# A change to a kernel

A Trainium2 kernel in Tile for eight cores. Each change is traced through the code before it is run; then its result is given, and at the end why.

## The inputs

From the reference program:

~~~python
D_MODEL = 1024
BATCH = 1
SEQ = 2048
DEPTH = 1
CHUNK = 64
SSD_HEADS = 16
SSD_HEAD_DIM = 64
SSD_INNER = SSD_HEADS * SSD_HEAD_DIM
SSD_GROUPS = 2
SSD_STATE = 128
SSD_CONV = 4
SSD_SCAN_CHUNK = CHUNK
CONV_DIM = SSD_INNER + 2 * SSD_GROUPS * SSD_STATE
SB_HEADS = 16
SB_HEAD_DIM = 64
SB_INNER = SB_HEADS * SB_HEAD_DIM
SB_BLOCK = 128
N_BRANCH = 2
IN_SIZES = (SSD_INNER, CONV_DIM, SSD_HEADS, SB_INNER, SB_INNER, SB_INNER, SB_INNER, N_BRANCH * D_MODEL)
IN_COLS = sum(IN_SIZES)
EPS = 1e-6
kernel_name = "hybrid_ssd_stickbreaking_gated_block"
_drawn_inputs = setup_float32
def setup_float32(seed: int = 0) -> dict:
    key = jax.random.key(0)
    ks = jax.random.split(key, 16)
    f32 = jnp.float32
    x = jax.random.normal(ks[0], (BATCH, SEQ, D_MODEL), f32)
    norm_pre = 1.0 + 0.05 * jax.random.normal(ks[1], (DEPTH, D_MODEL), f32)
    w_in = jax.random.normal(ks[2], (DEPTH, D_MODEL, IN_COLS), f32) * D_MODEL ** -0.5
    b_gate = 0.02 * jax.random.normal(ks[3], (DEPTH, N_BRANCH * D_MODEL), f32)
    conv_w = jax.random.normal(ks[4], (DEPTH, SSD_CONV, CONV_DIM), f32) * SSD_CONV ** -0.5
    conv_b = 0.02 * jax.random.normal(ks[5], (DEPTH, CONV_DIM), f32)
    u = jax.random.uniform(ks[6], (DEPTH, SSD_HEADS), f32)
    dt0 = jnp.exp(u * (math.log(0.1) - math.log(0.001)) + math.log(0.001))
    dt_bias = dt0 + jnp.log(-jnp.expm1(-dt0))
    a_log = jnp.log(jax.random.uniform(ks[7], (DEPTH, SSD_HEADS), f32, 1.0, 16.0))
    d_skip = 1.0 + 0.05 * jax.random.normal(ks[8], (DEPTH, SSD_HEADS), f32)
    ssd_norm = 1.0 + 0.05 * jax.random.normal(ks[9], (DEPTH, SSD_INNER), f32)
    w_ssd_proj = jax.random.normal(ks[10], (DEPTH, SSD_INNER, D_MODEL), f32) * SSD_INNER ** -0.5
    w_sb_proj = jax.random.normal(ks[11], (DEPTH, SB_INNER, D_MODEL), f32) * SB_INNER ** -0.5
    w_out = jax.random.normal(ks[12], (DEPTH, D_MODEL, D_MODEL), f32) * D_MODEL ** -0.5
    norm_post = 1.0 + 0.05 * jax.random.normal(ks[13], (DEPTH, D_MODEL), f32)
    return {"x": x, "norm_pre": norm_pre, "w_in": w_in, "b_gate": b_gate,
            "conv_w": conv_w, "conv_b": conv_b, "dt_bias": dt_bias, "a_log": a_log,
            "d_skip": d_skip, "ssd_norm": ssd_norm, "w_ssd_proj": w_ssd_proj,
            "w_sb_proj": w_sb_proj, "w_out": w_out, "norm_post": norm_post}
def setup_float32(seed=0):
    import zlib
    import numpy as np
    out = dict(_drawn_inputs(seed))
    spreads = {}
    factors = {'b_gate': 8.0, 'conv_b': 2.862, 'd_skip': 3.058}
    for name, (base, spread) in spreads.items():
        noise = np.random.default_rng([zlib.crc32(name.encode()), seed]).standard_normal(out[name].shape)
        drawn = base * np.exp(spread * noise) if base else spread * noise
        out[name] = __import__('jax').numpy.asarray(drawn.astype(out[name].dtype))
    for name, factor in factors.items():
        out[name] = (out[name] * factor).astype(out[name].dtype)
    return out
def setup_inputs():
    return {k: jnp.asarray(v).astype(jnp.bfloat16) for k, v in setup_float32(0).items()}
~~~

## The kernel

This version passes the check below. Parts that the changes do not touch are left out, as marked.

~~~python
import concourse.bass as bass
from concourse import mybir
from contextlib import ExitStack
F32 = mybir.dt.float32
BF = mybir.dt.bfloat16
FP16 = mybir.dt.float16
AF = mybir.ActivationFunctionType
OP = mybir.AluOpType
# ... lines 9 to 14 stand in the diff
class K:
    def __init__(self, tc, ins, outs, es):
        self.tc, self.nc, self.ins = tc, tc.nc, ins
        self.x = ins["x"][0]
        self.w_in = ins["w_in"][0].rearrange("(k p) n -> p k n", p=128)
        self.out = outs[0][0]
        self.const = es.enter_context(tc.sbuf_pool(name="const", bufs=1))
        self.wp = es.enter_context(tc.sbuf_pool(name="wp", bufs=1))
        self.act = es.enter_context(tc.sbuf_pool(name="act", bufs=1))
        self.work = es.enter_context(tc.sbuf_pool(name="work", bufs=1))
        self.ps_z = es.enter_context(tc.psum_pool(name="psz", bufs=4))
        self.ps_av = es.enter_context(tc.psum_pool(name="psav", bufs=2))
        self.ps_m = es.enter_context(tc.psum_pool(name="psm", bufs=2))
    def misc(self, name="m", dt=F32, n=512):
        return self.ps_m.tile([128, n], dt, name=name, tag="m")
    def run(self):
        nc = self.nc
# ... lines 32 to 81 stand in the diff
    def loads(self):
        nc, ins = self.nc, self.ins
        const, wp = self.const, self.wp
        pid = nc.sync.partition_id()
        self.pid = pid
        self.xo = [self.work.tile([128, 1024], BF, name=f"xo{i}", tag=f"hn{i}") for i in range(2)]
        self.xh = self.work.tile([6, 1024], BF, name="xh", tag="seg1")
        for hf in range(2):
            nc.sync.dma_start(out=self.xo[hf][:], in_=self.x[bass.ds(pid * 128 + hf * 1024, 128), :])
        for hf in range(2):
            off = (pid * 128 + 2045) % 2048 if hf == 0 else pid * 128 + 1021
            nc.sync.dma_start(out=self.xh[hf * 3:hf * 3 + 3, :], in_=self.x[bass.ds(off, 3), :])
        npre = const.tile([128, 8], BF, name="npre")
        nc.scalar.dma_start(out=npre[:], in_=ins["norm_pre"][0].rearrange("(k p) -> p k", p=128))
        self.npre = npre
        cwBC = const.tile([128, 4, 4], BF, name="cwBC")
        cbBC = const.tile([128, 4], BF, name="cbBC")
# ... lines 99 to 102 left out
        ones_f = const.tile([128, 128], F32, name="ones_f")
        nc.gpsimd.memset(ones_f[:], 1.0)
        self.ones_f = ones_f
        flags = const.tile([6, 8], F32, name="flags")
        nc.gpsimd.affine_select(out=flags[:], in_=ones_f[0:6, 0:8], pattern=[[4, 8]], compare_op=OP.is_gt,
                                fill=0.0, base=-2, channel_multiplier=1)
        self.hmask = const.tile([6, 1], F32, name="hmask")
        nc.sync.dma_start(out=self.hmask[:], in_=flags[:, bass.ds(pid, 1)])
        dtb = const.tile([128, 2], BF, name="dtb")
        alog = const.tile([128, 2], BF, name="alog")
        dsk = const.tile([128, 2], BF, name="dsk")
        for t, nm in ((alog, "a_log"), (dtb, "dt_bias"), (dsk, "d_skip")):
            nc.sync.dma_start(out=t[:], in_=ins[nm][:, bass.ds(pid * 2, 2)].to_broadcast([128, 2]))
        self.dtb, self.dsk, self.alog = dtb, dsk, alog
# ... lines 117 to 121 left out
        ones = const.tile([128, 128], BF, name="ones")
        nc.vector.tensor_copy(ones[:], ones_f[:])
        self.ones = ones
        def sel(name, dt, op, mult, step):
            t = const.tile([128, 128], dt, name=name)
            nc.gpsimd.affine_select(out=t[:], in_=ones_f[:], pattern=[[step, 128]], compare_op=op,
                                    fill=0.0, base=0, channel_multiplier=mult)
            return t
        self.ident = sel("ident", BF, OP.is_equal, 1, -1)
        epst = const.tile([128, 1], F32, name="epst")
        nc.vector.memset(epst[:], EPS)
        self.epst = epst
# ... lines 134 to 136 left out
        self.tri_ld = sel("tri_ld", BF, OP.is_ge, -1, 1)
# ... lines 138 to 151 left out
    def slab(self, name, off, t=None):
        if t is None:
            t = self.wp.tile([128, 8, 128], BF, name=name)
        self.nc.sync.dma_start(out=t[:, :, 0:128], in_=self.w_in[:, :, bass.ds(self.pid * 128 + off, 128)])
        return t
    def loads2(self):
        nc, ins, const, wp, pid = self.nc, self.ins, self.const, self.wp, self.pid
        wv = wp.tile([128, 8, 130], BF, name="wv")
        nc.vector.tensor_copy(wv[0:1, 0, 0:1], self.hown[0:1, 0, 0, 0:1])
        self.wv = self.slab("wv", 4624, wv)
        nc.sync.dma_start(out=wv[:, :, 128:130], in_=self.w_in[:, :, bass.ds(pid * 2 + 2560, 2)])
        self.wxs = self.slab("wxs", 1024)
        self.wz = self.slab("wz", 0)
        self.wzb = self.slab("wzb", 5648)
        cw = const.tile([128, 4], BF, name="cw")
        cbrow = const.tile([128, 128], BF, name="cbrow")
        nc.vector.memset(cbrow[:], 0.0)
        nc.sync.dma_start(out=cw[:], in_=ins["conv_w"][0].rearrange("t c -> c t")[bass.ds(pid * 128, 128), :])
        nc.sync.dma_start(out=cbrow[0:1, :], in_=ins["conv_b"][:, bass.ds(pid * 128, 128)])
        self.cbrow = cbrow
        cwf = self.cwf
        diag = const.tile([128, 4, 128], BF, name="diag")
        self.diag = diag
        nc.vector.tensor_copy(cwf[:, 0, :], cw[:])
        for t in range(4):
            nc.gpsimd.tensor_tensor(diag[:, t, :], self.ident[:], cwf[:, 0, t:t + 1].to_broadcast([128, 128]), OP.mult)
    def loads3(self):
        nc, ins, const, wp = self.nc, self.ins, self.const, self.wp
        wg = wp.tile([128, 4, 8, 512], BF, name="wg", tag="big")
        self.wg = wg
        nc.vector.tensor_copy(wg[0:1, 0, 0, 0:1], self.hown[0:1, 1, 0, 0:1])
        for i in range(4):
            nc.sync.dma_start(out=wg[:, i], in_=self.w_in[:, :, 6672 + i * 512: 6672 + (i + 1) * 512])
        bg = const.tile([128, 16], BF, name="bg")
        nc.sync.dma_start(out=bg[:], in_=ins["b_gate"][0].rearrange("(m p) -> p m", p=128))
        snorm = const.tile([128, 8], BF, name="snorm")
# ... lines 188 to 194 stand in the diff
        nc, work, act = self.nc, self.work, self.act
        nc.scalar.preload_act_table_set(T_EXP)
        hown = act.tile([128, 2, 8, 128], BF, name="hown", tag="hown")
        self.hown = hown
        self.hT = []
# ... lines 200 to 202 left out
        for hf in range(2):
            junk = work.tile([128, 1024], BF, name="junk", tag="junk")
            nc.scalar.activation(junk[:], self.xo[hf][:], AF.Square, accum_out=ss[:, hf:hf + 1])
            nc.scalar.activation(rs[:, hf:hf + 1], ss[:, hf:hf + 1], AF.Ln, bias=self.epst[:], scale=1.0 / 1024)
            nc.scalar.activation(rs[:, hf:hf + 1], rs[:, hf:hf + 1], AF.Exp, scale=-0.5)
            hn = self.xo[hf]
            nc.vector.tensor_scalar(hn[:], hn[:], rs[:, hf:hf + 1], None, OP.mult)
            pt = self.misc("pt", BF, 1024)
            for k in range(8):
                nc.tensor.transpose(pt[:, k * 128:(k + 1) * 128], hn[:, k * 128:(k + 1) * 128], self.ident[:])
            nc.vector.tensor_tensor(hown[:, hf], pt[:].rearrange("p (k r) -> p k r", k=8),
                                    self.npre[:].unsqueeze(2).to_broadcast([128, 8, 128]), OP.mult)
            ht = self.wp.tile([128, 8, 8, 128], BF, name=f"hT{hf}", tag=f"hT{hf}")
            self.hT.append(ht)
            self.allgather(ht[:].rearrange("p r k l -> p r (k l)"), hown[:, hf].rearrange("p k l -> p (k l)"), ht[:])
            if hf == 0:
# ... lines 219 to 222 left out
        junk = work.tile([128, 1024], BF, name="junk", tag="junk")
        nc.scalar.activation(junk[0:6, :], xh[:], AF.Square, accum_out=ss[0:6, 2:3])
        nc.scalar.activation(rs[0:6, 2:3], ss[0:6, 2:3], AF.Ln, bias=self.epst[0:6], scale=1.0 / 1024)
        nc.scalar.activation(rs[0:6, 2:3], rs[0:6, 2:3], AF.Exp, scale=-0.5)
        nc.scalar.activation(self.aneg[:], self.alog[:], AF.Exp)
        nc.vector.tensor_scalar(self.aneg[:], self.aneg[:], -1.0, None, OP.mult)
        hh = xh
        nc.vector.tensor_scalar(hh[:], xh[:], rs[0:6, 2:3], self.hmask[:], OP.mult, OP.mult)
        pt = self.misc("pth", BF, 1024)
        for k in range(8):
            nc.tensor.transpose(pt[:, k * 6:(k + 1) * 6], hh[:, k * 128:(k + 1) * 128], self.ident[0:6, 0:6])
        hal = act.tile([128, 8, 6], BF, name="hal")
        nc.vector.tensor_tensor(hal[:], pt[:, 0:48].rearrange("p (k r) -> p k r", k=8),
                                self.npre[:].unsqueeze(2).to_broadcast([128, 8, 6]), OP.mult)
        bcxa = work.tile([128, 4, 2, 131], BF, name="bcxa", tag="seg0")
        bcx = []
        for b in range(4):
            p = self.misc("pbc")
            for k in range(8):
                nc.tensor.matmul(p[:, 0:256].rearrange("p (h l) -> p h l", h=2), self.wBC[:, k, b * 128:(b + 1) * 128],
                                 hown[:, :, k, :], start=(k == 0), stop=(k == 7))
# ... lines 244 to 248 left out
            bcx.append(t)
        nc.scalar.preload_act_table_set(T_SILU)
        src = self.wp.tile([128, 8, 2, 256], BF, name="bcsrc", tag="wBC")
        for b in range(4):
            p = self.misc("pbcc")
# ... lines 254 to 257 left out
            nc.scalar.activation(src[:, 4 * g, w, :], p[:, 0:256], AF.Silu, bias=self.cbBC[:, b:b + 1])
            nc.gpsimd.tensor_copy(src[:, 4 * g + 1:4 * g + 4, w, :], src[:, 4 * g:4 * g + 1, w, :].to_broadcast([128, 3, 256]))
        self.BCT = act.tile([128, 8, 2, 256], BF, name="BCT")
        self.alltoall(self.BCT[:].rearrange("p r a b -> p r (a b)"), src[:].rearrange("p r a b -> p r (a b)"), self.BCT[:])
    def allgather(self, dst, src, whole):
        with self.tc.collective(replica_groups=GROUPS, shared_outs=[whole], sems=1) as cc:
            inc = cc.remote_dma_broadcast_einops(dst, src, remote_sem=cc.sems[0], repeat="R p f -> S p R f")
            cc.wait_inc(cc.sems[0], inc, acquire=[whole])
    def alltoall(self, dst, src, whole):
# ... lines 267 to 278 stand in the diff
                for k in range(8):
                    nc.tensor.matmul(pg[:, mm * 256:(mm + 1) * 256].rearrange("p (h l) -> p h l", h=2),
                                     self.wg[:, m // 4, k, (m % 4) * 128:(m % 4 + 1) * 128], self.hown[:, :, k, :],
# ... lines 282 to 288 stand in the diff
        self.w_ssd, self.w_sb = wpr[:, 0], wpr[:, 1]
# ... lines 290 to 298 stand in the diff
    def proj(self, w, c, name):
        nc = self.nc
        p = self.misc(name)
        for k in range(8):
# ... lines 303 to 309 stand in the diff
        def pk():
            p = self.proj(self.wk, c, "pk")
            t = act.tile([128, 512], BF, name=f"k{c}")
            nc.vector.tensor_copy(t[:], p[:])
            s["k"] = t
        def pq():
            p = self.proj(self.wq, c, "pq")
            for h in range(2):
                hs = slice(h * 64, (h + 1) * 64)
                nc.vector.tensor_copy(self.qp[c % 2][h][hs, :], p[hs, :])
        def pv(b2):
            if b2 == 0:
                s["v"] = act.tile([128, 4, 2, 65], BF, name=f"v{c}")
                nc.gpsimd.memset(s["v"][:, :, :, 64:65], -1.0)
                s["dtr"] = work.tile([128, 4, 2], F32, name="dtr", bufs=2)
            pv = self.misc("pv")
            for bb in range(2):
                r = (c % 2) * 4 + b2 * 2 + bb
                for k in range(8):
                    nc.tensor.matmul(pv[:, bb * 130:(bb + 1) * 130], self.hT[hf][:, r, k, :], self.wv[:, k, :],
                                     start=(k == 0), stop=(k == 7))
            pvv = pv[:, 0:260].rearrange("p (b n) -> p b n", b=2)
# ... lines 332 to 337 stand in the diff
            if c == 0:
                nc.gpsimd.memset(t[:, 0:3], 0.0)
            else:
                nc.gpsimd.tensor_copy(t[:, 0:3], self.st[c - 1]["xbc"][:, 512:515])
            nc.vector.tensor_copy(t[:, 3:515], p[:])
            s["xbc"] = t
        def conv():
            t = s["xbc"]
            p = self.misc("pxc")
            for b in range(4):
                sl = p[:, b * 128:(b + 1) * 128]
                for tt in range(4):
# ... lines 350 to 372 stand in the diff
                              start=start, stop=stop)
    def sp_stage(self, c):
        nc, work = self.nc, self.work
        s = self.st[c]
        dt = work.tile([128, 4, 2], F32, name="dt", bufs=2)
        nc.scalar.activation(dt[:], s["dtr"][:], AF.Softplus)
        s["dt"] = dt
        s["sp"] = {}
        for j in range(4 * c + 4):
            q0 = max(0, j - 4 * c)
            w = 512 - 128 * q0
# ... lines 384 to 400 stand in the diff
        nc, work = self.nc, self.work
        s = self.st[c]
        q0 = max(0, j - 4 * c)
        w = 512 - 128 * q0
        for h in range(2):
            z = self.ps_z.tile([128, 512], F32, name="zt", tag="z")
            self.z_mm(z, c, j, h, w, q0, True, False)
            nc.tensor.matmul(z[:, :w], self.ntri[:], s["sp"][j, h][:], start=False, stop=True)
            wt = work.tile([128, 512], BF, name="wt", bufs=4)
            nc.scalar.activation(wt[:, :w], z[:, :w], AF.Exp, scale=0.125)
            if j >= 4 * c:
                nc.gpsimd.affine_select(out=wt[:, 0:128], in_=wt[:, 0:128], pattern=[[1, 128]],
                                        compare_op=OP.is_gt, fill=0.0, base=0, channel_multiplier=-1)
# ... lines 414 to 419 stand in the diff
        n = 4 - q0
        for h in range(2):
            wt, acc = s["wt"].pop((j, h)), s["acc"][h]
            av = self.ps_av.tile([128, 4, 65], F32, name="av")
            for qb in range(q0, 4):
                nc.tensor.matmul(av[:, qb, :], wt[:, (qb - q0) * 128:(qb - q0 + 1) * 128],
                                 self.st[cj]["v"][:, jj, h, :], start=True, stop=True)
            if j == 0:
                nc.vector.tensor_copy(acc[:], av[:, :, 0:64])
            else:
                E = work.tile([128, 4], F32, name="E", bufs=4)
                nc.vector.tensor_scalar(E[:, q0:4], av[:, q0:4, 64], 1.0, None, OP.add)
                nc.gpsimd.tensor_tensor(acc[:, q0:4, :], acc[:, q0:4, :], E[:, q0:4].unsqueeze(2).to_broadcast([128, n, 64]), OP.mult)
                nc.vector.tensor_tensor(acc[:, q0:4, :], acc[:, q0:4, :], av[:, q0:4, 0:64], OP.add)
    def o_finish(self, c):
        nc, s = self.nc, self.st[c]
        obf = self.work.tile([128, 4, 128], BF, name="obf", bufs=1)
        for h in range(2):
            nc.vector.tensor_copy(obf[:, :, h * 64:(h + 1) * 64], s["acc"][h][:])
# ... lines 439 to 449 stand in the diff
        ahl = work.tile([128, 2, 4, 2], BF, name="ahl")
        nc.vector.tensor_copy(ahl[:, 0], adt[:])
        nc.vector.tensor_tensor(ahl[:, 1], adt[:], ahl[:, 0], OP.subtract)
        pa = self.misc("pa")
        for i in range(2):
            nc.tensor.matmul(pa[:, 0:8], self.tri_ld[:], ahl[:, i].rearrange("p a b -> p (a b)"), start=(i == 0), stop=(i == 1))
        for i in range(2):
            nc.tensor.matmul(pa[:, 8:16], self.ones[:], ahl[:, i].rearrange("p a b -> p (a b)"), start=(i == 0), stop=(i == 1))
        acs = work.tile([128, 2, 8], F32, name="acs")
# ... lines 459 to 481 stand in the diff
            nc.tensor.transpose(pb[:, b * 128:(b + 1) * 128], self.BCT[:, R, 0, hf * 128:(hf + 1) * 128], self.ident[:])
# ... lines 483 to 501 stand in the diff
        nc.scalar.activation(wst[:], wst[:], AF.Exp)
        dcy = work.tile([128, 4, 2, 128], BF, name="dcy", tag="dcy")
        for h in range(2):
            nc.scalar.activation(dcy[:, :, h, :], s["seg"][h][:], AF.Exp)
        eac = work.tile([128, 512], BF, name="eac")
        nc.scalar.activation(eac[:], s["bcs"][:], AF.Exp)
        nc.vector.tensor_tensor(wst[:], wst[:], dt[:].rearrange("p a b -> p (a b)"), OP.mult)
        nc.gpsimd.affine_select(out=dcy[:], in_=dcy[:], pattern=[[0, 8], [1, 128]], compare_op=OP.is_ge,
# ... lines 510 to 523 stand in the diff
        S_list = []
        for b in range(4):
            S_list.append(self.S_bf)
            if c == 3 and b == 3:
                break
            Sn = work.tile([128, 128], F32, name="Sn", bufs=2)
            Sb = work.tile([128, 128], BF, name="Sb", bufs=6)
            if self.S_prev is None:
                nc.vector.tensor_copy(Sn[:], pst[:, 0:128])
            else:
                for h in range(2):
                    nc.vector.scalar_tensor_tensor(Sn[:, h * 64:(h + 1) * 64], self.S_prev[:, h * 64:(h + 1) * 64],
                                                   dec[:, b * 2 + h:b * 2 + h + 1],
# ... lines 537 to 550 stand in the diff
            for h in range(2):
# ... lines 552 to 637 stand in the diff
        with tc.manual_schedule(engines={mybir.EngineType.Activation}):
            k.run()
~~~

## The check

Each version is built for the chip and then run in the instruction-level simulator with its race detector on. The run must end, and the outputs must be finite and agree with the reference within bounds. A version can fail by a data race, a semaphore race, a deadlock, NaN or inf, wrong values, a read of memory that it has not written, or a refusal by the build. The simulator fills memory that was never written with NaN and refuses most reads of bytes that still belong to an earlier tile. Tile gives a tile its slot at its first write; tiles of one tag take their slots in the order in which the code first writes them, while other ready work may be reordered; a deadlock over slots is found when the kernel is built. The race detector takes semaphore waits and drains, with what follows from them, as order. Queue order serves between TensorE's matmuls and transposes, except in the row-tile case below; on another engine it does not order a compute instruction's write after an earlier compute instruction's read, whatever the distance. It also counts as data races, when nothing orders them, two engines on one PSUM bank and 32-partition quadrant, reads included; two matmuls from different row tiles of one tiling mode into one bank and quadrant; and two Pool instructions in which different Q7 cores both read or both write the same 16 partitions, the cores being counted from each operand's start partition. A wait on an engine's compute instruction covers its earlier compute instructions. Most reads of SBUF or PSUM bytes last written under another tensor's name are refused, padding included.

## Change 1, to the kernel above

~~~diff
--- before.py
+++ after.py
@@ -9,6 +9,7 @@
 GROUPS = [list(range(8))]
 EPS = 1e-6
 T_SILU = "silu_and_others"
+T_TANH = "exp_and_others"
 T_EXP = "natural_log_exp_and_others"
 def input_shard_spec():
     return {}
@@ -32,50 +33,70 @@
         self.loads()
         self.prologue()
         self.st = [dict() for _ in range(4)]
-        self.g_h = [self.act.tile([128, 8, 128], BF, name=f"g{i}", tag=f"g{i}") for i in range(2)]
-        self.o_h = [self.act.tile([128, 8, 128], BF, name=f"o{i}", tag=f"o{i}") for i in range(2)]
         self.S_prev = self.S_bf = None
         self.ax, self.tl = {}, {}
-        self.fill = []
-        for f in self.proj_pieces(0):
+        self.gA = self.act.tile([128, 8, 128], BF, name="gA")
+        self.oA = self.act.tile([128, 8, 128], BF, name="oA")
+        kqv = [self.kqv_pieces(c) for c in range(4)]
+        xz = [self.xz_pieces(c) for c in range(4)]
+        gate = self.gate_pieces()
+        for f in kqv[0]:
             f()
         for c in range(4):
-            self.silu_stage(c)
+            n = 4 * c + 4
+            if c == 1:
+                ht, pid = self.hT[1], self.pid
+                for i in range(2):
+                    nc.sync.dma_start(out=self.hown[:, 1, :, i * 64:(i + 1) * 64],
+                                      in_=ht[:, bass.ds(pid // 2 + 4 * i, 1), :, bass.ds((pid % 2) * 64, 64)].rearrange("p a k l -> p (a k) l"))
             if c == 2:
                 self.load_wout()
+            fill = self.weave(xz[c], self.ssd_pre_steps(c))
+            if c == 1:
+                fill = self.weave(fill, gate[0:2])
+            if c == 2:
+                fill = self.weave(gate[6:8], fill)
+            self.set_fill(fill, n)
+            self.sp_stage(c)
+            self.pump(99)
+            if c == 2:
+                self.load_wtail()
+            fill = self.ssd_post_steps(c)
             if c < 3:
-                self.fill += self.proj_pieces(c + 1)
-            if c < 2:
-                g = self.gate_pieces(c)
-                self.fill = [f for p in zip(self.fill, g) for f in p] + self.fill[len(g):] + g[len(self.fill):]
-            n = 4 * c + 4
-            slots = 2 * n
-            self.rate = len(self.fill) / (1.5 * n + 1.0)
-            self.credit = 0.0
-            self.sp_stage(c)
+                fill = self.weave(fill, kqv[c + 1])
+            if c == 1:
+                fill = self.weave(fill, gate[2:6])
+            if c == 3:
+                t0 = self.tail_pieces(0)
+                fill = [f for p in zip(fill[:4], t0[:3] + [lambda: None]) for f in p] + fill[4:]
+                fill += t0[3:] + self.tail_pieces(1) + self.tail_pieces(2)[:2]
+            self.set_fill(fill, n)
+            self.nc.scalar.preload_act_table_set(T_TANH)
+            self.exp_begin(c)
             self.exp_a(c, 0)
+            self.silus(c)
             for j in range(n):
+                if c == 3 and j == 1:
+                    self.gate_tanh(99)
+                    self.nc.scalar.preload_act_table_set(T_EXP)
                 if j + 1 < n:
                     self.exp_a(c, j + 1)
-                if j == 1:
-                    self.ssd_post(c)
-                    if c % 2 == 1:
-                        self.exchange(c // 2, "S")
-                    if c == 3:
-                        self.fill = self.tail_pieces(0) + self.tail_pieces(1)[:3]
-                        self.rate = len(self.fill) / (n - 3.0)
-                self.pump()
+                self.pump(1)
                 self.exp_b(c, j)
             self.pump(99)
             self.o_finish(c)
-            if c % 2 == 1:
-                self.exchange(c // 2, "O")
-            if c == 1:
-                self.load_wtail()
-        for f in self.tail_pieces(1)[3:]:
+            if c > 0:
+                self.exchange(c - 1, "O")
+        for f in self.tail_pieces(2)[2:]:
             f()
-    def pump(self, n=None):
-        self.credit += self.rate if n is None else n
+    @staticmethod
+    def weave(a, b):
+        items = [((i + 0.5) / len(a), 0, f) for i, f in enumerate(a)] + [((i + 0.5) / len(b), 1, f) for i, f in enumerate(b)]
+        return [f for _, _, f in sorted(items, key=lambda t: t[:2])]
+    def set_fill(self, fill, slots):
+        self.fill, self.credit, self.rate = list(fill), 0.999, len(fill) / slots
+    def pump(self, n):
+        self.credit += self.rate * n
         while self.credit >= 1 and self.fill:
             self.credit -= 1
             self.fill.pop(0)()
@@ -188,7 +209,9 @@
         nc.sync.dma_start(out=snorm[:], in_=ins["ssd_norm"][0].rearrange("(k p) -> p k", p=128))
         npost = const.tile([128, 1024], BF, name="npost")
         nc.sync.dma_start(out=npost[:], in_=ins["norm_post"][:, :].to_broadcast([128, 1024]))
-        self.snorm, self.npost = snorm, npost
+        self.npost = npost
+        self.snf = const.tile([128, 8], F32, name="snf")
+        nc.vector.tensor_copy(self.snf[:], snorm[:])
         self.bgf = const.tile([128, 16], F32, name="bgf")
         nc.vector.tensor_copy(self.bgf[:], bg[:])
     def prologue(self):
@@ -267,12 +290,13 @@
         with self.tc.collective(replica_groups=GROUPS, shared_outs=[whole], sems=1) as cc:
             inc = cc.remote_dma_broadcast_einops(dst, src, remote_sem=cc.sems[0], rearrange="R P S F -> S P R F")
             cc.wait_inc(cc.sems[0], inc, acquire=[whole])
-    def gate_pieces(self, part):
+    def gate_pieces(self):
         nc = self.nc
-        if part == 0:
-            self.th = self.act.tile([128, 16, 256], BF, name="th", tag="th")
-        th = self.th
+        self.gt = []
         def piece(m2):
+            if m2 == 0:
+                self.th = self.act.tile([128, 16, 256], BF, name="th", tag="th")
+            th = self.th
             pg = self.misc("pg")
             for mm in range(2):
                 m = m2 * 2 + mm
@@ -282,7 +306,8 @@
                                      start=(k == 0), stop=(k == 7))
             nc.vector.tensor_tensor(th[:, m2 * 2:m2 * 2 + 2, :], pg[:].rearrange("p (a b) -> p a b", a=2),
                                     self.bgf[:, m2 * 2:m2 * 2 + 2].unsqueeze(2).to_broadcast([128, 2, 256]), OP.add)
-        return [lambda m2=m2: piece(m2) for m2 in range(part * 4, part * 4 + 4)]
+            self.gt.append(m2)
+        return [lambda m2=m2: piece(m2) for m2 in range(8)]
     def load_wtail(self):
         nc = self.nc
         wpr = self.wp.tile([128, 2, 8, 1024], BF, name="wpr", tag="big")
@@ -290,9 +315,12 @@
         nc.sync.dma_start(out=self.w_ssd, in_=self.ins["w_ssd_proj"][0].rearrange("(k p) n -> p k n", p=128))
         nc.sync.dma_start(out=self.w_sb, in_=self.ins["w_sb_proj"][0].rearrange("(k p) n -> p k n", p=128))
         for k in range(8):
-            nc.gpsimd.tensor_tensor(self.w_ssd[:, k, :], self.w_ssd[:, k, :], self.snorm[:, k:k + 1].to_broadcast([128, 1024]), OP.mult)
-    def gate_tanh(self):
-        self.nc.scalar.activation(self.th[:], self.th[:], AF.Tanh, scale=0.5)
+            nc.vector.tensor_scalar(self.w_ssd[:, k, :], self.w_ssd[:, k, :], self.snf[:, k:k + 1], None, OP.mult)
+    def gate_tanh(self, n):
+        for _ in range(min(n, len(self.gt))):
+            m2 = self.gt.pop(0)
+            t = self.th[:, m2 * 2:m2 * 2 + 2, :]
+            self.nc.scalar.activation(t, t, AF.Tanh, scale=0.5)
     def load_wout(self):
         self.w_out = self.wp.tile([128, 8, 1024], BF, name="w_out", tag="hT0")
         self.nc.sync.dma_start(out=self.w_out[:], in_=self.ins["w_out"][0].rearrange("(k p) n -> p k n", p=128))
@@ -303,7 +331,7 @@
             nc.tensor.matmul(p[:].rearrange("p (r l) -> p r l", r=4), w[:, k, :],
                              self.hT[c // 2][:, (c % 2) * 4:(c % 2) * 4 + 4, k, :], start=(k == 0), stop=(k == 7))
         return p
-    def proj_pieces(self, c):
+    def kqv_pieces(self, c):
         nc, act, work = self.nc, self.act, self.work
         s = self.st[c]
         hf = c // 2
@@ -332,6 +360,10 @@
             nc.vector.tensor_copy(s["v"][:, b2 * 2:b2 * 2 + 2, :, 0:64], pvv[:, :, 0:128].rearrange("p b (h d) -> p b h d", h=2))
             nc.vector.tensor_tensor(s["dtr"][:, b2 * 2:b2 * 2 + 2, :], pvv[:, :, 128:130],
                                     self.dtb[:].unsqueeze(1).to_broadcast([128, 2, 2]), OP.add)
+        return [pk, pq, lambda: pv(0), lambda: pv(1)]
+    def xz_pieces(self, c):
+        nc, act, work = self.nc, self.act, self.work
+        s = self.st[c]
         def pxs():
             p = self.proj(self.wxs, c, "pxs")
             t = act.tile([128, 515], BF, name="xbc", bufs=2)
@@ -350,23 +382,21 @@
                     nc.tensor.matmul(sl, t[:, b * 128 + tt:b * 128 + tt + 128], self.diag[:, tt, :], start=(tt == 0), stop=False)
                 nc.tensor.matmul(sl, self.row0[:], self.cbrow[:], start=False, stop=True)
             xs = work.tile([128, 4, 2, 64], BF, name="xs", bufs=2)
-            nc.vector.tensor_copy(xs[:].rearrange("p a b c -> p (a b c)"), p[:])
+            nc.vector.tensor_scalar(xs[:].rearrange("p a b c -> p (a b c)"), p[:], 0.5, None, OP.mult)
             s["xs"] = xs
         def pz(nm, w):
             p = self.proj(w, c, "p" + nm)
             t = work.tile([128, 512], BF, name=nm, bufs=2)
-            nc.vector.tensor_copy(t[:], p[:])
+            nc.vector.tensor_scalar(t[:], p[:], 0.5, None, OP.mult)
             s[nm] = t
-        return [pk, pq, lambda: pv(0), lambda: pv(1), pxs, lambda: pz("zs", self.wz), conv, lambda: pz("zb", self.wzb)]
-    def silu_stage(self, c):
+        return [pxs, lambda: pz("zs", self.wz), conv, lambda: pz("zb", self.wzb)]
+    def silus(self, c):
         nc, s = self.nc, self.st[c]
-        nc.scalar.preload_act_table_set(T_SILU)
         xs = s["xs"][:].rearrange("p a b c -> p (a b c)")
-        nc.scalar.activation(xs, xs, AF.Silu)
-        nc.scalar.activation(s["zs"][:], s["zs"][:], AF.Silu)
-        nc.scalar.activation(s["zb"][:], s["zb"][:], AF.Silu)
-        if c == 2:
-            self.gate_tanh()
+        for x in (xs, s["zs"][:], s["zb"][:]):
+            th = self.work.tile([128, 512], BF, name="sth", tag="junk")
+            nc.scalar.activation(th[:], x, AF.Tanh)
+            nc.vector.scalar_tensor_tensor(x, th[:], 1.0, x, OP.add, OP.mult)
     def z_mm(self, z, c, j, h, w, q0, start, stop):
         cj, jj = j // 4, j % 4
         self.nc.tensor.matmul(z[:, :w], self.st[cj]["k"][:, jj * 128:(jj + 1) * 128], self.qp[c % 2][h][:, q0 * 128:512],
@@ -384,17 +414,15 @@
             for h in range(2):
                 z = self.ps_z.tile([128, 512], F32, name="z", tag="z")
                 self.z_mm(z, c, j, h, w, q0, True, True)
-                sp = work.tile([128, w], FP16, name=f"sp{w}", bufs=26 if w == 512 else 2)
+                sp = work.tile([128, w], FP16, name=f"sp{w}", bufs=24 if w == 512 else 2)
                 nc.scalar.activation(sp[:], z[:, :w], AF.Softplus, scale=0.125)
                 if j >= 4 * c:
                     nc.gpsimd.affine_select(out=sp[:, 0:128], in_=sp[:, 0:128], pattern=[[1, 128]],
                                             compare_op=OP.is_gt, fill=0.0, base=0, channel_multiplier=-1)
                 s["sp"][j, h] = sp
-            if j == 1:
-                self.ssd_pre(c)
-            self.credit += self.rate / 2
-            self.pump(0)
-        nc.scalar.preload_act_table_set(T_EXP)
+            self.pump(1)
+    def exp_begin(self, c):
+        work, s = self.work, self.st[c]
         s["acc"] = [work.tile([128, 4, 64], F32, name=f"acc{h}", bufs=1) for h in range(2)]
         s["wt"] = {}
     def exp_a(self, c, j):
@@ -414,6 +442,7 @@
             s["wt"][j, h] = wt
     def exp_b(self, c, j):
         nc, work = self.nc, self.work
+        self.gate_tanh(1)
         s = self.st[c]
         q0 = max(0, j - 4 * c)
         cj, jj = j // 4, j % 4
@@ -439,11 +468,18 @@
         pt = self.misc("pto", BF, 1024)
         for qb in range(4):
             nc.tensor.transpose(pt[:, qb * 128:(qb + 1) * 128], obf[:, qb, :], self.ident[:])
-        nc.vector.tensor_tensor(self.o_h[c // 2][:, (c % 2) * 4:(c % 2) * 4 + 4, :].rearrange("p a b -> p (a b)"),
-                                pt[:, 0:512], s["zb"][:], OP.mult)
-    def ssd_pre(self, c):
+        nc.vector.tensor_tensor(self.half_dst("O", c), pt[:, 0:512], s["zb"][:], OP.mult)
+    def half_dst(self, kind, c):
+        if c < 2:
+            t = self.gA if kind == "S" else self.oA
+            return t[:, c * 4:c * 4 + 4, :].rearrange("p a b -> p (a b)")
+        t = self.act.tile([128, 8, 64], BF, name=f"src{kind}{c}", tag=f"src{kind}")
+        self.st[c]["src" + kind] = t
+        return t[:].rearrange("p a b -> p (a b)")
+    def ssd_pre_steps(self, c):
+        return [lambda: self.pre0(c), lambda: self.pre1(c, 0), lambda: self.pre1(c, 1), lambda: self.pre2(c)]
+    def pre0(self, c):
         nc, work, s = self.nc, self.work, self.st[c]
-        hf = c // 2
         dt = s["dt"]
         adt = work.tile([128, 4, 2], F32, name="adt")
         nc.vector.tensor_tensor(adt[:], dt[:], self.aneg[:].unsqueeze(1).to_broadcast([128, 4, 2]), OP.mult)
@@ -459,23 +495,26 @@
         nc.vector.tensor_copy(acs[:].rearrange("p a b -> p (a b)"), pa[:, 0:16])
         wst = work.tile([128, 8], F32, name="wst")
         nc.vector.tensor_tensor(wst[:], acs[:, 1], acs[:, 0], OP.subtract)
-        s["acs"], s["wst"] = acs, wst
+        s["acs"], s["wst"], s["ahl"] = acs, wst, ahl
         s["seg"] = []
-        s["bc"] = []
-        bcs = work.tile([128, 512], F32, name="bcs", tag="yo")
-        for h in range(2):
-            p = self.misc("pbcast")
-            for b in range(4):
-                for i in range(2):
-                    nc.tensor.matmul(p[:, b * 128:(b + 1) * 128], ahl[:, i, b, h:h + 1].to_broadcast([128, 128]),
-                                     self.tri_ld[:], start=(i == 0), stop=(i == 1))
-            nc.vector.tensor_copy(bcs[h * 64:(h + 1) * 64, :], p[h * 64:(h + 1) * 64, :])
-            seg = work.tile([128, 4, 128], F32, name=f"seg{h}", tag=f"seg{h}")
-            for b in range(4):
-                nc.vector.tensor_scalar(seg[:, b, :], p[:, b * 128:(b + 1) * 128],
-                                        acs[:, 0, b * 2 + h:b * 2 + h + 1], 0.0, OP.subtract, OP.min)
-            s["seg"].append(seg)
-        s["bcs"] = bcs
+        s["bcs"] = work.tile([128, 512], F32, name="bcs", tag="yo")
+    def pre1(self, c, h):
+        nc, work, s = self.nc, self.work, self.st[c]
+        acs, ahl, bcs = s["acs"], s["ahl"], s["bcs"]
+        p = self.misc("pbcast")
+        for b in range(4):
+            for i in range(2):
+                nc.tensor.matmul(p[:, b * 128:(b + 1) * 128], ahl[:, i, b, h:h + 1].to_broadcast([128, 128]),
+                                 self.tri_ld[:], start=(i == 0), stop=(i == 1))
+        nc.vector.tensor_copy(bcs[h * 64:(h + 1) * 64, :], p[h * 64:(h + 1) * 64, :])
+        seg = work.tile([128, 4, 128], F32, name=f"seg{h}", tag=f"seg{h}")
+        for b in range(4):
+            nc.vector.tensor_scalar(seg[:, b, :], p[:, b * 128:(b + 1) * 128],
+                                    acs[:, 0, b * 2 + h:b * 2 + h + 1], 0.0, OP.subtract, OP.min)
+        s["seg"].append(seg)
+    def pre2(self, c):
+        nc, work, s = self.nc, self.work, self.st[c]
+        hf = c // 2
         pb = self.misc("pbt", BF, 1024)
         for b in range(4):
             R = (c % 2) * 4 + b
@@ -483,19 +522,13 @@
         Bn = work.tile([128, 4, 128], BF, name="Bn")
         nc.vector.tensor_copy(Bn[:].rearrange("p a b -> p (a b)"), pb[:, 0:512])
         s["Bn"] = Bn
-        xs = s["xs"]
-        xdt = work.tile([128, 4, 2, 128], BF, name="xdt", tag="xdt")
-        nc.gpsimd.memset(xdt[:, :, 0, 64:128], 0.0)
-        nc.gpsimd.memset(xdt[:, :, 1, 0:64], 0.0)
-        for h in range(2):
-            nc.gpsimd.tensor_tensor(xdt[:, :, h, h * 64:(h + 1) * 64], xs[:, :, h, :],
-                                    dt[:, :, h:h + 1].to_broadcast([128, 4, 64]), OP.mult)
-        xd = work.tile([128, 4, 2, 64], BF, name="xd")
-        nc.gpsimd.tensor_tensor(xd[:], xs[:], self.dsk[:].unsqueeze(1).unsqueeze(3).to_broadcast([128, 4, 2, 64]), OP.mult)
-        s["xdt"], s["xd"] = xdt, xd
-    def ssd_post(self, c):
+    def ssd_post_steps(self, c):
+        return [lambda: self.post0(c), lambda: self.post1(c), lambda: self.post2(c), lambda: self.post3(c), lambda: self.post4(c)]
+    def bt(self, c, b, w):
+        hf = c // 2
+        return self.BCT[:, (c % 2) * 4 + b, w, hf * 128:(hf + 1) * 128]
+    def post0(self, c):
         nc, work, s = self.nc, self.work, self.st[c]
-        hf = c // 2
         acs, wst, dt, xs = s["acs"], s["wst"], s["dt"], s["xs"]
         dec = work.tile([128, 8], F32, name="dec")
         nc.scalar.activation(dec[:], acs[:, 1], AF.Exp)
@@ -510,14 +543,28 @@
                                 fill=0.0, base=0, channel_multiplier=-1)
         xw = work.tile([128, 4, 2, 64], BF, name="xw")
         nc.gpsimd.tensor_tensor(xw[:], xs[:], wst[:].rearrange("p (a b) -> p a b", a=4).unsqueeze(3).to_broadcast([128, 4, 2, 64]), OP.mult)
-        def bt(b, w):
-            return self.BCT[:, (c % 2) * 4 + b, w, hf * 128:(hf + 1) * 128]
+        xdt = work.tile([128, 4, 2, 128], BF, name="xdt", tag="xdt")
+        nc.gpsimd.memset(xdt[:, :, 0, 64:128], 0.0)
+        nc.gpsimd.memset(xdt[:, :, 1, 0:64], 0.0)
+        for h in range(2):
+            nc.gpsimd.tensor_tensor(xdt[:, :, h, h * 64:(h + 1) * 64], xs[:, :, h, :],
+                                    dt[:, :, h:h + 1].to_broadcast([128, 4, 64]), OP.mult)
+        xd = work.tile([128, 4, 2, 64], BF, name="xd")
+        nc.gpsimd.tensor_tensor(xd[:], xs[:], self.dsk[:].unsqueeze(1).unsqueeze(3).to_broadcast([128, 4, 2, 64]), OP.mult)
+        s["xdt"], s["xd"], s["dec"], s["eac"], s["dcy"], s["xw"] = xdt, xd, dec, eac, dcy, xw
+    def post1(self, c):
+        nc, work, s = self.nc, self.work, self.st[c]
+        dcy = s["dcy"]
         psc = self.misc("psc")
         for b in range(4):
-            nc.tensor.matmul(psc[:, b * 128:(b + 1) * 128], bt(b, 0), bt(b, 1), start=True, stop=True)
+            nc.tensor.matmul(psc[:, b * 128:(b + 1) * 128], self.bt(c, b, 0), self.bt(c, b, 1), start=True, stop=True)
         attn = work.tile([128, 4, 2, 128], BF, name="attn", tag="attn")
         nc.vector.tensor_tensor(attn[:], dcy[:],
                                 psc[:].rearrange("p (a l) -> p a l", a=4).unsqueeze(2).to_broadcast([128, 4, 2, 128]), OP.mult)
+        s["attn"] = attn
+    def post2(self, c):
+        nc, work, s = self.nc, self.work, self.st[c]
+        xw, dec = s["xw"], s["dec"]
         pst = self.misc("pst")
         for b in range(4):
             nc.tensor.matmul(pst[:, b * 128:(b + 1) * 128], s["Bn"][:, b, :], xw[:, b].rearrange("p a b -> p (a b)"), start=True, stop=True)
@@ -537,14 +584,22 @@
                                                    pst[:, b * 128 + h * 64:b * 128 + (h + 1) * 64], OP.mult, OP.add)
             nc.gpsimd.tensor_copy(Sb[:], Sn[:])
             self.S_prev, self.S_bf = Sn, Sb
+        s["S"] = S_list
+    def post3(self, c):
+        nc, work, s = self.nc, self.work, self.st[c]
+        S_list, eac = s["S"], s["eac"]
         po = self.misc("po")
         yo = work.tile([128, 512], F32, name="yo", tag="yo")
         b0 = 1 if c == 0 else 0
         if c == 0:
             nc.gpsimd.memset(yo[:, 0:128], 0.0)
         for b in range(b0, 4):
-            nc.tensor.matmul(po[:, b * 128:(b + 1) * 128], S_list[b][:], bt(b, 1), start=True, stop=True)
+            nc.tensor.matmul(po[:, b * 128:(b + 1) * 128], S_list[b][:], self.bt(c, b, 1), start=True, stop=True)
         nc.vector.tensor_tensor(yo[:, b0 * 128:512], po[:, b0 * 128:512], eac[:, b0 * 128:512], OP.mult)
+        s["yo"] = yo
+    def post4(self, c):
+        nc, s = self.nc, self.st[c]
+        yo, attn = s["yo"], s["attn"]
         py = self.misc("py")
         for b in range(4):
             sl = slice(b * 128, (b + 1) * 128)
@@ -552,86 +607,96 @@
                 nc.tensor.matmul(py[:, sl], s["xdt"][:, b, h, :], attn[:, b, h, :], start=(h == 0), stop=False)
             nc.tensor.matmul(py[:, sl], s["xd"][:, b].rearrange("p a b -> p (a b)"), self.ident[:], start=False, stop=True)
         nc.vector.tensor_tensor(yo[:], py[:], yo[:], OP.add)
-        nc.gpsimd.tensor_tensor(self.g_h[hf][:, (c % 2) * 4:(c % 2) * 4 + 4, :].rearrange("p a b -> p (a b)"), yo[:], s["zs"][:], OP.mult)
-    def exchange(self, hf, kind):
-        i = "SO".index(kind)
-        src = (self.g_h, self.o_h)[i][hf]
-        if hf == 0:
-            if i == 0:
-                self.a0 = self.act.tile([128, 2, 8, 128], BF, name="a0", tag="hown")
-            dst = self.a0[:, i]
+        nc.gpsimd.tensor_tensor(self.half_dst("S", c), yo[:], s["zs"][:], OP.mult)
+        if c > 0:
+            self.exchange(c - 1, "S")
+    def exchange(self, rd, kind):
+        if rd == 0:
+            src = self.gA if kind == "S" else self.oA
+            if kind == "S":
+                self.a0 = self.act.tile([128, 2, 8, 128], BF, name="a0")
+            dst = self.a0[:, "SO".index(kind)]
         else:
-            dst = self.act.tile([128, 8, 128], BF, name="a1" + kind, tag=f"{'go'[i]}0")[:]
-        self.ax[hf, kind] = dst
+            src = self.st[rd + 1]["src" + kind]
+            dst = self.act.tile([128, 8, 64], BF, name=f"a{rd}{kind}", tag="aO" if kind == "O" else f"aS{rd}")[:]
+        self.ax[rd, kind] = dst
         self.alltoall(dst, src[:], dst)
-    def tail_pieces(self, hf):
-        t = self.tl.setdefault(hf, {})
-        return [lambda: self.tail_a(hf, t), lambda: self.tail_b(hf, t, 0, 0), lambda: self.tail_b(hf, t, 0, 1),
-                lambda: self.tail_b(hf, t, 1, 0), lambda: self.tail_b(hf, t, 1, 1), lambda: self.tail_c(hf, t, 0),
-                lambda: self.tail_c(hf, t, 1), lambda: self.tail_d(hf, t)]
-    def tail_a(self, hf, t):
+    def rows(self, rd):
+        return (128, slice(0, 128)) if rd == 0 else (64, slice(64 + 64 * rd, 128 + 64 * rd))
+    def tail_pieces(self, rd):
+        t = self.tl.setdefault(rd, {})
+        nb = 2 if rd == 0 else 1
+        return ([lambda: self.tail_a(rd, t)] + [lambda i=i, mh=mh: self.tail_b(rd, t, i, mh) for i in range(2) for mh in range(nb)]
+                + [lambda: self.tail_c(rd, t, 0), lambda: self.tail_c(rd, t, 1), lambda: self.tail_d(rd, t)])
+    def tail_a(self, rd, t):
         nc, work = self.nc, self.work
-        aS = self.ax[hf, "S"]
-        xr = work.tile([128, 1024], BF, name="xr", tag="hn0")
-        nc.sync.dma_start(out=xr[:], in_=self.x[bass.ds(self.pid * 128 + hf * 1024, 128), :])
-        sq = work.tile([128, 8, 128], BF, name="sq", tag="hn1")
+        aS = self.ax[rd, "S"]
+        n = self.rows(rd)[0]
+        r0 = self.pid * n + (0 if rd == 0 else 512 * (rd + 1))
+        xr = work.tile([n, 1024], BF, name="xr", tag="hn0")
+        nc.sync.dma_start(out=xr[:], in_=self.x[bass.ds(r0, n), :])
+        sq = work.tile([128, 8, n], BF, name="sq", tag="hn1")
         nc.vector.tensor_tensor(sq[:], aS, aS, OP.mult)
         p = self.misc("pss")
         for gi in range(2):
             for r in range(4):
-                nc.tensor.matmul(p[:, gi * 128:(gi + 1) * 128], self.ones[:], sq[:, gi * 4 + r, :], start=(r == 0), stop=(r == 3))
+                nc.tensor.matmul(p[:, gi * n:(gi + 1) * n], self.ones[:], sq[:, gi * 4 + r, :], start=(r == 0), stop=(r == 3))
         rstd = work.tile([128, 256], F32, name="rstd")
-        nc.scalar.activation(rstd[:], p[:, 0:256], AF.Ln, bias=self.epst[:], scale=1.0 / 512)
-        nc.scalar.activation(rstd[:], rstd[:], AF.Exp, scale=-0.5)
-        aN = work.tile([128, 8, 128], BF, name="aN", tag="dcy")
+        nc.scalar.activation(rstd[:, 0:2 * n], p[:, 0:2 * n], AF.Ln, bias=self.epst[:], scale=1.0 / 512)
+        nc.scalar.activation(rstd[:, 0:2 * n], rstd[:, 0:2 * n], AF.Exp, scale=-0.5)
+        aN = work.tile([128, 8, n], BF, name="aN")
         for gi in range(2):
             nc.vector.tensor_tensor(aN[:, gi * 4:gi * 4 + 4, :], aS[:, gi * 4:gi * 4 + 4, :],
-                                    rstd[:, gi * 128:(gi + 1) * 128].unsqueeze(1).to_broadcast([128, 4, 128]), OP.mult)
+                                    rstd[:, gi * n:(gi + 1) * n].unsqueeze(1).to_broadcast([128, 4, n]), OP.mult)
         t["xr"], t["aN"] = xr, aN
-    def tail_b(self, hf, t, i, mh):
+    def tail_b(self, rd, t, i, mh):
         nc, work, th = self.nc, self.work, self.th
-        src, w = ((t["aN"], self.w_ssd), (self.ax.get((hf, "O")), self.w_sb))[i]
+        n, cols = self.rows(rd)
+        nm = 4 if rd == 0 else 8
+        src, w = ((t["aN"], self.w_ssd), (self.ax.get((rd, "O")), self.w_sb))[i]
         if i == 1 and mh == 0:
-            t["mg"] = work.tile([128, 8, 128], BF, name="mg", tag="attn")
-        rows = slice(hf * 128, hf * 128 + 128)
+            t["mg"] = work.tile([128, 8, n], BF, name="mg", tag="attn")
         p = self.misc("pyp")
-        for m4 in range(4):
-            m = mh * 4 + m4
+        for m4 in range(nm):
+            m = mh * nm + m4
             for r in range(8):
-                nc.tensor.matmul(p[:, m4 * 128:(m4 + 1) * 128], w[:, r, m * 128:(m + 1) * 128], src[:, r, :], start=(r == 0), stop=(r == 7))
-        tt = work.tile([128, 4, 128], F32, name=f"tg{i}{mh}", tag=f"seg{mh}" if i == 0 else "tg1")
-        nc.vector.scalar_tensor_tensor(tt[:], th[:, i * 8 + mh * 4:i * 8 + mh * 4 + 4, rows], 1.0,
-                                       p[:].rearrange("p (a b) -> p a b", a=4), OP.add, OP.mult)
+                nc.tensor.matmul(p[:, m4 * n:(m4 + 1) * n], w[:, r, m * 128:(m + 1) * 128], src[:, r, :], start=(r == 0), stop=(r == 7))
+        tt = work.tile([128, nm, n], F32, name=f"tg{rd}{i}{mh}", tag=f"seg{mh}" if i == 0 else "tg1")
+        nc.vector.scalar_tensor_tensor(tt[:], th[:, i * 8 + mh * nm:i * 8 + mh * nm + nm, cols], 1.0,
+                                       p[:].rearrange("p (a b) -> p a b", a=nm), OP.add, OP.mult)
         t[i, mh] = tt
         if i == 1:
-            nc.vector.tensor_tensor(t["mg"][:, mh * 4:mh * 4 + 4, :], t[0, mh][:], tt[:], OP.add)
-    def tail_c(self, hf, t, nh):
+            nc.vector.tensor_tensor(t["mg"][:, mh * nm:mh * nm + nm, :], t[0, mh][:], tt[:], OP.add)
+    def tail_c(self, rd, t, nh):
         nc, work = self.nc, self.work
+        n = self.rows(rd)[0]
         if nh == 0:
-            t["s2"] = work.tile([128, 2], F32, name="s2")
+            t["s2"] = work.tile([n, 2], F32, name="s2")
         p = self.misc("pout")
         for m in range(8):
-            nc.tensor.matmul(p[:], t["mg"][:, m, :], self.w_out[:, m, nh * 512:(nh + 1) * 512], start=(m == 0), stop=(m == 7))
-        jk = work.tile([128, 512], BF, name="jk", tag="junk")
-        nc.scalar.activation(jk[:], p[:], AF.Square, accum_out=t["s2"][:, nh:nh + 1])
+            nc.tensor.matmul(p[0:n, :], t["mg"][:, m, :], self.w_out[:, m, nh * 512:(nh + 1) * 512], start=(m == 0), stop=(m == 7))
+        jk = work.tile([n, 512], BF, name="jk", tag="junk")
+        nc.scalar.activation(jk[:], p[0:n, :], AF.Square, accum_out=t["s2"][:, nh:nh + 1])
         t["po", nh] = p
-    def tail_d(self, hf, t):
+    def tail_d(self, rd, t):
         nc, work = self.nc, self.work
+        n = self.rows(rd)[0]
         s2, xr = t["s2"], t["xr"]
-        r2 = work.tile([128, 1], F32, name="r2")
+        r2 = work.tile([n, 1], F32, name="r2")
         nc.vector.tensor_tensor(r2[:], s2[:, 0:1], s2[:, 1:2], OP.add)
-        nc.scalar.activation(r2[:], r2[:], AF.Ln, bias=self.epst[:], scale=0.25 / 1024)
+        nc.scalar.activation(r2[:], r2[:], AF.Ln, bias=self.epst[0:n], scale=0.25 / 1024)
         nc.scalar.activation(r2[:], r2[:], AF.Exp, scale=-0.5)
         nc.vector.tensor_scalar(r2[:], r2[:], 0.5, None, OP.mult)
-        res = work.tile([128, 1024], BF, name="res", tag="xdt")
+        res = work.tile([n, 1024], BF, name="res", tag="xdt")
         for nh in range(2):
             sl = slice(nh * 512, (nh + 1) * 512)
-            rt = work.tile([128, 512], F32, name="rt", tag="yo")
-            nc.vector.scalar_tensor_tensor(rt[:], t["po", nh][:], r2[:], self.npost[:, sl], OP.mult, OP.mult)
+            rt = work.tile([n, 512], F32, name="rt", tag="yo")
+            nc.vector.scalar_tensor_tensor(rt[:], t["po", nh][0:n, :], r2[:], self.npost[0:n, sl], OP.mult, OP.mult)
             nc.vector.tensor_tensor(res[:, sl], rt[:], xr[:, sl], OP.add)
-        ev = self.wp.tile([128, 8, 1024], BF, name="ev", tag="hT1")[:]
+        ev = self.wp.tile([n, 8, 1024], BF, name="ev", tag="hT1")[:]
         self.allgather(ev, res[:], ev)
-        nc.sync.dma_start(out=self.out[hf * 1024:(hf + 1) * 1024, :].rearrange("(r p) d -> p r d", p=128), in_=ev)
+        g0 = 0 if rd == 0 else 512 * (rd + 1)
+        nc.sync.dma_start(out=self.out[g0:g0 + 8 * n, :].rearrange("(r p) d -> p r d", p=n), in_=ev)
 def kernel(tc, ins, outs):
     with ExitStack() as es:
         k = K(tc, ins, outs, es)
~~~

### Trace

1. Hunks in order.
 - T_TANH names a new table set.
 - `run` is rewritten: gA/oA, new piece lists, a `hown` refill at c == 1, `weave`, `set_fill`, `pump`.
 - `snf` [128,8] F32 replaces the bf16 `snorm` use.
 - `gate_pieces` allocates `th` at m2 == 0 and lists finished pieces in `gt`.
 - `load_wtail` scales on VectorE; `gate_tanh` works per piece.
 - `proj_pieces` splits into kqv and xz; `xs`, `zs`, `zb` are halved.
 - `silus` uses Tanh, with `sth` on tag `junk`.
 - `sp{w}` goes from 26 to 24 bufs at w == 512; `exp_begin` is split off.
 - `half_dst`, and the pre/post steps of the SSD.
 - Exchange and tail take three rounds: n = 128, 64, 64.

2. `hown` refill: does the row map agree with the tail? At c == 1, half i takes block `pid // 2 + 4 * i` of hT[1], columns `(pid % 2) * 64`. The rows are 1024 + 512i + 64·pid. `tail_a` uses r0 = pid·64 + 512·(rd+1): 1024 for rd 1 and 1536 for rd 2. The `th` columns are 128:192 and 192:256, which match `hown[:, 1, :, 0:64]` and `64:128`. The output rows g0 = 1024 and 1536, in 8·64 rows, match as well. The gate pieces read `hown` after the refill in program order, so Tile's dependencies cover it.

3. Gates: are all eight pieces and tanhs done before `wg` goes and before the tail? gate[0:2] are issued in sp of c = 1, gate[2:6] in its exp loop, gate[6:8] in sp of c = 2. `self.pump(99)` drains the fill before `load_wtail` takes tag `big`. `exp_b` pops one tanh per trip: c = 1 has 8 trips and c = 2 has 12, so the eight are gone before c = 3. `th` is first written by piece 0, before any reader.

4. `silus`: 0.5x is stored, then (tanh(x/2) + 1)·(x/2) = silu(x). The operands are SBUF tiles, legal on both engines. `silus(c)` stands after `exp_a(c, 0)` and before the first pump that can run `post0`, so `xdt`, `xd` and `xw` see silued `xs`. `zb` is read in `o_finish`, later still.

5. Fill at c = 3. `t0` has 1 + 4 + 3 = 8 items; the list has 4·2 + 1 + 5 + 6 + 2 = 22 items over 16 slots, so the rate is 1.375. At j = 0 the credit is 2.374, and `post0` and `tail_a(0)` run. `tail_a` uses Ln while T_TANH was the last preload; T_EXP is preloaded only at j == 1. Does a wrong table result? The Trainium skill's ScalarE page says a function missing from the active set gives garbage, but that the back end normally puts a load before every activation that needs one. What `preload_act_table_set` adds to that is not printed. This stays a doubt that the printed lines do not settle.

6. Tags in the tail. `tail_b(0, 0, mh)` takes `seg0`/`seg1` after `post0` has read `s["seg"]`. `mg` on `attn` is first written in t0[4] (m index i == 1, mh == 0 is t0[3]), after `post4`; the index that counts is t0[3], and it follows `post4` in the list. `rt` on `yo` and `res` on `xdt` come after `post4` too. `ev` on `hT1` comes after the last hT[1] readers, xz[3] in sp of c = 3. No cycle shows here.

7. Exchange rounds. `exchange(0, "S")` is called from `post4(1)`, when gA holds c = 0 and c = 1; O follows at the end of c = 1. Rounds 1 and 2 use `src{kind}` tiles of [128,8,64], matching their destinations. `tail_b(2, 1, 0)` runs after `exchange(2, "O")`. Each reader has its writer earlier.

8. The `sp` pool: is 24 enough? The line is `bufs=24 if w == 512 else 2`, with `q0 = max(0, j - 4 * c)` and `w = 512 - 128 * q0`.
 - c = 0: w is 512 only at j = 0, so 2 tiles.
 - c = 1: j = 0..4, 10 tiles.
 - c = 2: j = 0..8, 18 tiles.
 - c = 3: j = 0..12, since j = 12 gives q0 = 0. That is 13·2 = 26 tiles.
 The old constant 26 equals this count.

9. Can any of the first 24 be released before the 25th is written? The readers of `s["sp"][j, h]` are the Softplus write's `affine_select` (for j ≥ 4c, so not j = 0..11) and `nc.tensor.matmul(z[:, :w], self.ntri[:], s["sp"][j, h][:], ...)` in `exp_a`. The fill pieces do not touch `sp`. The first `exp_a(3, ·)` is called only after `self.sp_stage(c)` has emitted all 16 trips. So the 25th tile, (12, 0), needs the release of (0, 0), whose reader is emitted later.

10. Could reordering save it? The kernel runs under `manual_schedule(engines={mybir.EngineType.Activation})`, so ScalarE keeps code order: Softplus (12, 0) stands before every later Softplus and Exp. TensorE work may move, so is the matmul of `exp_a(3, 0)` free to run early? It first writes `zt`, tag `z`, in `ps_z` with bufs=4. Tiles of tag `z` are first written in code order: (12,0), (12,1), (13,0), (13,1) precede it and fill all four slots, and (14,0) to (15,1) come next. Each of these is released only by its own Softplus, which is behind the stuck (12, 0). `zt` therefore never gets a slot, and the `ntri` matmul that would free `sp` (0, 0) never runs.

11. Older tiles do not help: c = 2's 18 are all consumed by its `exp_a` calls, so c = 3 starts with 24 free slots, and 26 are needed at once. The cycle is Softplus (12,0) → slot of sp (0,0) → `ntri` matmul → `zt` slot → Softplus (12,0).

12. Space: the change adds a few KiB per partition (`gA`, `oA`, `a0`, `aN`, the src and a tiles) against removed `g`/`o` tiles and 2 KiB of `sp`; with parts left out, the total cannot be formed.

13. Weighing: the slot cycle at c = 3, j = 12 is certain on every schedule and is met while the kernel is built. The Ln table question would matter only in a run. The forecast is a deadlock over the `sp512` slots.

Verdict before the run: it deadlocks (chance of passing: 4 in 100).

### Result

The version deadlocked.

~~~text
concourse.bass_interp.DeadlockException: Deadlock detected!
Tile xr_3154 (needed by I-3155, InstDMACopy from kernel.py::637) is waiting for a slot of tag 'hn0' of pool 'work' (bufs=1); all of that tag's slots are held by xr_2621.
Tile sp512_2514 (needed by I-2515, InstActivation from kernel.py::418) is waiting for a slot of tag 'sp512' (without tag= or offset=, a tile's tag is its name) of pool 'work' (bufs=24); all of that tag's slots are held by sp512_2327, sp512_2331, sp512_2347, sp512_2351, sp512_2355, sp512_2359, sp512_2378, sp512_2382, sp512_2386, sp512_2390, sp512_2405, sp512_2409, sp512_2413, sp512_2417, sp512_2436, sp512_2440, sp512_2444, sp512_2448, sp512_2475, sp512_2479, sp512_2483, sp512_2487, sp512_2506, sp512_2510.
Tile z_2543 (needed by I-2544, InstMatmult from kernel.py::402) is waiting for a slot of tag 'z' (without tag= or offset=, a tile's tag is its name) of pool 'psz' (bufs=4); all of that tag's slots are held by z_2512, z_2517, z_2533, z_2538.
If the tiles on a line above must be live at the same time, raise bufs= for their tag or give some of them another tag.
Core 0, ins I-2516, InstTensorScalarAffineSelect from kernel.py::420 deadlocked waiting for instruction I-2515, InstActivation from kernel.py::418 to complete in instruction I-2516
Core 0, ins I-2520, InstActivation from kernel.py::418 deadlocked waiting for instruction I-2515, InstActivation from kernel.py::418 to start in instruction I-2520
Core 0, ins I-2521, InstTensorScalarAffineSelect from kernel.py::420 deadlocked waiting for instruction I-2520, InstActivation from kernel.py::418 to complete in instruction I-2521
Core 0, ins I-2536, InstActivation from kernel.py::418 deadlocked waiting for instruction I-2520, InstActivation from kernel.py::418 to start in instruction I-2536
Core 0, ins I-2546, InstActi
~~~

## Trying a fix

Steps 8 to 11 found this fault: the 24 holders listed for sp512_2514 are those 24 tiles, and z_2543 is the blocked zt. `bufs=26` restores the count. Moving `aN` to the dead `hown` slot repays its 2 KiB; xr_3154 merely waits on tail 0.

~~~diff
--- before.py
+++ after.py
@@ -415,5 +415,5 @@
                 z = self.ps_z.tile([128, 512], F32, name="z", tag="z")
                 self.z_mm(z, c, j, h, w, q0, True, True)
-                sp = work.tile([128, w], FP16, name=f"sp{w}", bufs=24 if w == 512 else 2)
+                sp = work.tile([128, w], FP16, name=f"sp{w}", bufs=26 if w == 512 else 2)
                 nc.scalar.activation(sp[:], z[:, :w], AF.Softplus, scale=0.125)
                 if j >= 4 * c:
@@ -645,5 +645,5 @@
         nc.scalar.activation(rstd[:, 0:2 * n], p[:, 0:2 * n], AF.Ln, bias=self.epst[:], scale=1.0 / 512)
         nc.scalar.activation(rstd[:, 0:2 * n], rstd[:, 0:2 * n], AF.Exp, scale=-0.5)
-        aN = work.tile([128, 8, n], BF, name="aN")
+        aN = self.act.tile([128, 8, n], BF, name="aN", tag="hown")
         for gi in range(2):
             nc.vector.tensor_tensor(aN[:, gi * 4:gi * 4 + 4, :], aS[:, gi * 4:gi * 4 + 4, :],
~~~

All 26 sp512 tiles of c = 3 then get slots before its first `exp_a`. The two extra slots cost 2 KiB per partition, and `aN` gives 2 KiB back by living in `hown`, whose last printed readers are the gate pieces of c = 2. The total stays that of the failing version. Remaining risks are a space total never proven and the table question of step 5, or a race that the deadlock hid. Chance of passing: 73 in 100.

The patched version passed the check.

The run confirms that the patched version builds without the deadlock and that the race the forecast feared does not show; it was not run on a chip. `bufs=26` cures the fault. One identification above was wrong: z_2543 is not `zt` but the score tile `z` of (14, 0) in `sp_stage`, the next one after the four holders (12, 0) to (13, 1). `zt` stands further behind it in the same tag, so the cycle is unchanged. The patch gives up the 2 KiB per partition that the change had saved on this tag. Moving `aN` to the `hown` slot was not tested alone, so its need is not proven. `tag="dcy"`, where `aN` stood before the change, was not tried; at c = 3 `tail_a(0)` now stands between `post0` and `post1`, and `post1` still reads `dcy`.

## Why change 1 failed

The deciding rule comes from the stated check: a tile takes its slot at its first write, and tiles of one tag are first written in code order. Before the change the same loop was protected by a slot count equal to the largest number of full-width tiles live at once. With that count restored, the producer loop no longer needs a reader that stands behind it.

On a chip. The build stops while the instructions are being ordered, so no program exists and nothing reaches a chip.

The trace in hindsight. The forecast was right. Step 8 decided it by the count, and steps 9 to 11 closed the cycle. One slip stands in step 6: it first puts the first write of `mg` in t0[4]; that write is in t0[3], as the same sentence then says, and its conclusion holds. Step 10's reading of `manual_schedule` is borne out by I-2536 waiting for I-2520 to start. Step 5's doubt, `Ln` in `tail_a(0)` while T_TANH was the last preload, was not settled by the deadlock. The patched version keeps those lines and passes the check; what the load does on a chip is not run. Step 12 left the space total open because parts of the code are left out; the patched version was accepted by the build.

To carry over. When a change lowers `bufs` on a tag whose tiles are all produced in one loop and consumed only after it, count the tiles live at the largest trip (here `c = 3`, j = 0 to 12, two heads). Then check whether the freeing reader can get its own slots before the producer loop ends.
